# A change to a kernel

A Trainium2 kernel in Tile. Each change is traced through the code before it is run; then its result is given, and at the end why.

## The inputs

From the reference program:

~~~python
D_MODEL = 1024
BATCH = 1
SEQ = 256
DEPTH = 2
D_FF = 2816
FFN_HALF = 0.5
DN_HEAD_DIM = 128
DN_HEADS = D_MODEL // 128
DN_WIDTH = DN_HEADS * DN_HEAD_DIM
DN_CONV = 4
DN_CHUNK = 64
SB_HEAD_DIM = 128
SB_HEADS = D_MODEL // 128
SB_WIDTH = SB_HEADS * SB_HEAD_DIM
SB_BLOCK = 128
IN_SIZES = (3 * DN_WIDTH, DN_WIDTH, DN_HEADS, DN_HEADS, SB_WIDTH, SB_WIDTH, SB_WIDTH, D_MODEL, D_MODEL)
N_IN = 4 * DN_WIDTH + 2 * DN_HEADS + 3 * SB_WIDTH + 2 * D_MODEL
RMS_EPS = 1e-6
L2_EPS = 1e-6
GRID_W = 64
Q_BLOCK = 128
ROPE_THETA = 10000.0
EPS = 1e-6
MLA_HEADS = 6
MLA_NOPE = 64
MLA_ROPE = 32
MLA_V = 64
MLA_Q_RANK = 256
MLA_KV_RANK = 128
GQA_HEADS = 6
GQA_KV_HEADS = 2
GQA_DIM = 64
GMLP_GROUPS = 4
GMLP_DIM = 64
GMLP_CHUNK = 128
W_A = MLA_HEADS * MLA_V
W_B = GQA_HEADS * GQA_DIM
W_C = GMLP_GROUPS * GMLP_DIM
D_MIX = W_A + W_B + W_C
IN_SPLITS = (MLA_Q_RANK, MLA_KV_RANK, MLA_ROPE, W_B, GQA_KV_HEADS * GQA_DIM, GQA_KV_HEADS * GQA_DIM, 2 * W_C)
D_IN = 1568
MEM_HEADS = 4
def setup_inputs(seed=0):
    out = dict(first_inputs(seed))
    for name, value in second_inputs(seed + 1).items():
        if name != "x":
            out[name + "_2"] = value
    return out
def setup_inputs(seed=0):
    import zlib
    import numpy as np
    out = dict(_drawn_inputs(seed))
    spreads = {}
    factors = {'mla_q_norm_2': 3.368,
     'gqa_q_norm_2': 4.169,
     'gqa_k_norm_2': 4.681,
     'gmlp_v_norm_2': 3.744,
     'gmlp_b_s_2': 4.189,
     'mem_x_norm_2': 8.0,
     'mem_kv_norm_2': 8.0,
     'ffn_conv_b_2': 8.0}
    for name, (base, spread) in spreads.items():
        noise = np.random.default_rng([zlib.crc32(name.encode()), seed]).standard_normal(out[name].shape)
        drawn = base * np.exp(spread * noise) if base else spread * noise
        out[name] = __import__('jax').numpy.asarray(drawn.astype(out[name].dtype))
    for name, factor in factors.items():
        out[name] = (out[name] * factor).astype(out[name].dtype)
    return out
~~~

## The kernel

This version passes the check below. Parts that the changes do not touch are left out, as marked.

~~~python
import math
from contextlib import ExitStack, contextmanager
import numpy as np
import concourse.bass as bass
import concourse.tile as tile
from concourse import mybir
F32 = mybir.dt.float32
F32R = mybir.dt.float32r
BF16 = mybir.dt.bfloat16
AF = mybir.ActivationFunctionType
ALU = mybir.AluOpType
AX = mybir.AxisListType
PSUM = bass.MemoryType.PSUM
P = 128
S = 256
# ... lines 16 to 24 left out
class Clocked:
# ... lines 26 to 28 left out
        self.engine = getattr(net.tc.nc, name)
    def __getattr__(self, op):
        f = getattr(self.engine, op)
        def call(out, *args, **kw):
            r = f(out, *args, **kw)
            if op == "dma_start":
                s = self.net.cur
                s.time = max(s.time, self.net.clk["dma"] if self.name == "sync" else 0.0) + 2500.0
            else:
                n = 1
                for d in (args[0] if op == "tensor_reduce" else out).shape[1:]:
                    n *= d
                if op == "tensor_tensor_scan":
                    n *= 2
                fixed, rate = self.RATE[self.name]
                self.net.tick(self.name, fixed + n * rate)
            return r
        return call
class Engines:
    def __init__(self, net):
        self.scalar, self.vector, self.gpsimd, self.sync = (
            Clocked(net, n) for n in ("scalar", "vector", "gpsimd", "sync"))
        self.tensor = net.tc.nc.tensor
class Stream:
    def __init__(self, gen=None, group="", limit=99, time=0.0):
        self.gen, self.group, self.limit = gen, group, limit
        self.time, self.engine, self.done, self.wait = time, None, False, None
class Net:
    RAWS = 3
    SLOTS = 5
    LATENCY = 200.0
    AHEAD = 2
    def __init__(self, ctx, tc, a):
        self.tc, self.a = tc, a
        self.cur = Stream()
        self.clk = {"tensor": 0.0, "scalar": 0.0, "vector": 0.0, "gpsimd": 0.0, "dma": 0.0}
        self.gaps = {e: [] for e in self.clk}
        nc = self.nc = Engines(self)
        self.cp = ctx.enter_context(tc.tile_pool(name="cp", bufs=1))
        self.wp = ctx.enter_context(tc.tile_pool(name="wp", bufs=1))
        self.sp = ctx.enter_context(tc.tile_pool(name="sp", bufs=1))
        self.ps = ctx.enter_context(tc.tile_pool(name="ps", bufs=1, space=PSUM))
        self.n = 0
        self.streams = []
        self.raw_specs, self.parts = [], []
        self.raw_tiles, self.pairs = {}, {}
        self.raws_emitted = self.emitted = self.released = self.taken = 0
        tc.nc.scalar.preload_act_table_set("natural_log_exp_and_others")
        self.x = self.cp.tile([P, 2, D], F32, name="x")
        self.load_x(0)
        self.eps = self.cp.tile([P, 1], F32, name="eps")
        nc.vector.memset(self.eps, EPS)
        self.ones = self.cp.tile([P, P], F32, name="ones")
        nc.vector.memset(self.ones, 1.0)
    def load_x(self, t):
        for e in range(2):
            c = slice(e * 512, (e + 1) * 512)
            self.tc.nc.sync.dma_start(self.x[:, t, c], self.a["x"][0, t * P:(t + 1) * P, c])
    def const(self, name, shape):
        c = self.cp.tile(shape, F32, name=name)
        self.tc.nc.sync.dma_start(c, self.a[name])
        return c
# ... lines 91 to 97 stand in the diff
        self.ropeB = const("c_ropeB", [P, 2, 2, 32])
    def t(self, shape, tag, dt=F32, bufs=1, pool=None):
        self.n += 1
        pool = pool or (self.sp if tag in KEEP else self.lp)
        return pool.tile(shape, dt, tag=tag, name=f"{tag}_{self.n}", bufs=bufs)
    def acc(self):
        return self.t([P, 512], "acc", bufs=4, pool=self.ps)
    def pp(self):
        return self.t([P, 512], "pp", bufs=4, pool=self.ps)
    def tick(self, engine, ns):
        s = self.cur
        ready = s.time + (self.LATENCY if s.engine != engine else 0.0)
        s.engine = engine
        gaps = self.gaps[engine]
        while gaps and gaps[0][1] < self.clk["tensor"]:
            gaps.pop(0)
        for i, (a, b) in enumerate(gaps):
            start = max(a, ready)
            if start + ns <= b:
                s.time = start + ns
                gaps[i:i + 1] = [(x, y) for x, y in ((a, start), (s.time, b)) if y - x > 60.0]
                return
        start = max(self.clk[engine], ready)
        if engine != "tensor" and start - self.clk[engine] > 60.0:
            gaps.append((self.clk[engine], start))
        self.clk[engine] = s.time = start + ns
    @contextmanager
    def aside(self, time=None):
        old = self.cur
        self.cur = Stream(time=old.time if time is None else time)
        self.cur.engine = old.engine
        try:
            yield self.cur
        finally:
            self.cur = old
    def event(self):
        s = Stream(time=self.cur.time)
        s.engine, s.done = self.cur.engine, True
        return s
    def spawn(self, gen, group="", limit=99, first=False):
        s = Stream(gen, group, limit, self.cur.time)
        s.engine = self.cur.engine
        self.streams.insert(0 if first else len(self.streams), s)
        return s
    def ready(self, s):
        return s.time + (self.LATENCY if s.engine != "tensor" else 0.0)
    def blocked(self, s):
        if s.wait is not None and s.wait.done:
            if s.wait.time > s.time:
                s.time, s.engine = s.wait.time, s.wait.engine
            s.wait = None
        return s.wait is not None
    def step(self, s):
        old, self.cur = self.cur, s
        try:
            s.wait = next(s.gen)
        except StopIteration:
            s.done = True
        self.cur = old
    def drive(self, main):
        main = Stream(main, time=self.cur.time)
        while not main.done:
# ... lines 160 to 173 left out
            if s.done and s is not main:
                self.streams.remove(s)
        assert not self.streams
    def split(self, hi, lo, src):
        self.nc.scalar.activation(hi, src, AF.Copy)
        self.nc.vector.tensor_tensor(lo, src, hi.bitcast(F32), op=ALU.subtract)
    def plan(self, w, k0, kn, c0, c, by_col=False):
        r = len(self.raw_specs)
        self.raw_specs.append((w, k0, kn, c0, c, by_col))
        if by_col:
            cuts = [(slice(0, kn), slice(i, i + P)) for i in range(0, c, P)]
        else:
            kg = max(1, min(kn, 1024 // c))
            cuts = [(slice(i, min(i + kg, kn)), slice(0, c)) for i in range(0, kn, kg)]
        for i, q in enumerate(cuts):
            self.parts.append((r, q, i == len(cuts) - 1))
    def plan_rows(self, w, c0, c, kn=8, step=4):
        for k in range(0, kn, step):
            self.plan(w, k, min(step, kn - k), c0, c)
    def load(self):
        r = self.raws_emitted
        if r >= len(self.raw_specs):
            return
        w, k0, kn, c0, c, _ = self.raw_specs[r]
        raw = self.t([P, 2048], "raw", bufs=self.RAWS, pool=self.wp)[:, :kn * c].rearrange("p (k c) -> p k c", k=kn)
        self.clk["dma"] = max(self.clk["dma"], self.cur.time) + kn * c * 1.6
        self.tc.nc.sync.dma_start(raw, w[k0 * P:(k0 + kn) * P, c0:c0 + c].rearrange("(k p) c -> p k c", p=P))
        self.raw_tiles[r] = (raw, self.clk["dma"] + 2000.0)
        self.raws_emitted += 1
    def fill(self, upto=None):
        clk = self.clk
        with self.aside(0.0):
            while self.raws_emitted < min(self.RAWS, len(self.raw_specs)):
                self.load()
        while self.emitted < min(len(self.parts), self.released + self.SLOTS):
            r, (ks, cs), last = self.parts[self.emitted]
            raw, there = self.raw_tiles[r]
            now = clk["tensor"]
            soon = self.emitted - self.taken < (self.AHEAD if upto is None else upto)
            if not (soon and (upto or there <= now + 1000.0)) and max(clk["scalar"], clk["vector"], there) > now:
                break
            src = raw[:, ks, cs]
            k, m = src.shape[1], src.shape[2]
            hi, lo = (self.t([P, 1024], tag, F32R, bufs=self.SLOTS, pool=self.wp)[:, :k * m].rearrange(
                "p (k c) -> p k c", k=k) for tag in ("whi", "wlo"))
            with self.aside(max(there, now)):
                self.split(hi, lo, src)
                self.pairs[self.emitted] = (hi, lo, self.event())
                if last:
                    del self.raw_tiles[r]
                    self.load()
            self.emitted += 1
    def take(self):
        self.fill(1)
        hi, lo, ev = self.pairs.pop(self.taken)
        self.taken += 1
        yield ev
        return hi, lo
    def takes(self, n):
        pairs = []
        for _ in range(n):
            pairs.append((yield from self.take()))
        return pairs
    def release(self, n=1):
        self.released += n
    def mm(self, out, l, r, start=True, stop=True):
        n = 1
        for d in r.shape[1:]:
            n *= d
        self.nc.tensor.matmul(out, l, r, start=start, stop=stop)
        self.tick("tensor", max(n, 256) * 0.4180 if r.dtype == F32R else max(n, l.shape[-1]) * 1.70)
# ... lines 245 to 251 stand in the diff
        self.mm(out, l[1], r[0], False, stop)
    def cut(self, pair, k, c0, c):
        if isinstance(pair, list):
            return pair[k][0][:, c0:c0 + c], pair[k][1][:, c0:c0 + c]
        return pair[0][:, k, c0:c0 + c], pair[1][:, k, c0:c0 + c]
    def mmB(self, out, w, xT, kn=8):
        for k in range(kn):
            self.mm3(out, self.cut(w, k, 0, P), self.cut(xT, k, 0, S), k == 0, k == kn - 1)
            yield
    def projA(self, xT, n, done, kn=8, joins=None, bank=None, apart=False):
        apart = apart or joins is not None
        wt, ends, accs = [], [], []
        def product(t, k):
            self.mm3(accs[t], self.cut(xT, k, t * P, P), wt[k], k == 0, k == kn - 1)
        def weights():
            hi, lo = yield from self.take()
            wt.extend((hi[:, i], lo[:, i]) for i in range(hi.shape[1]))
            ends.append(len(wt) - 1)
        for t in range(2):
            if joins is not None:
                for j in joins[t]:
                    yield j
            accs.append((bank or self.acc)()[:, :n])
            for k in range(kn if apart else 0):
                if len(wt) <= k:
                    yield from weights()
                product(t, k)
                if t == 1 and k in ends:
                    self.release()
                yield
            if apart:
                with self.aside():
                    done(t, accs[t])
        if apart:
            return
        k = 0
        while k < kn:
            yield from weights()
            for t in range(2):
                for i in range(k, len(wt)):
                    product(t, i)
                    yield
                if len(wt) == kn:
                    if t == 1:
                        self.release()
                    with self.aside():
                        done(t, accs[t])
            if len(wt) < kn:
                self.release()
            k = len(wt)
    def bcast_load(self, src, n, tag, bufs=1):
        g = self.t([P, n], tag, bufs=bufs)
        self.tc.nc.sync.dma_start(g, src.rearrange("(o n) -> o n", o=1).to_broadcast([P, n]))
        return g
    def rstd(self, ss, n, tag, scale):
        nc = self.nc
        r = self.t([P, n], tag, bufs=2)
        nc.scalar.activation(r, ss, AF.Ln, bias=self.eps, scale=scale)
        nc.scalar.activation(r, r, AF.Exp, scale=-0.5)
        return r
    def norm_first(self, x):
        nc = self.nc
# ... lines 314 to 318 left out
    def norm(self, x, gain, out, ss=None):
        nc = self.nc
        if ss is None:
            ss = self.norm_first(x)
        junk = self.t([P, 512], "junk", BF16)
        with self.aside():
# ... lines 325 to 328 left out
            for e in range(2):
                c = slice(e * 512, (e + 1) * 512)
                nc.vector.tensor_tensor(out[:, c], x[:, c], gain[:, c], op=ALU.mult)
        self.cur.time, self.cur.engine = done.time, done.engine
# ... lines 333 to 335 left out
        with self.aside():
            nc.scalar.activation(out[:, 512:], out[:, 512:], AF.Copy, scale=r)
        nc.vector.tensor_scalar(out[:, :512], out[:, :512], r, None, op0=ALU.mult)
    def transpose_split(self, src, hi, lo, t, n=8, k0=0):
        for k in range(0, n, 4):
            m = min(4, n - k)
            p = self.pp()
            for j in range(m):
                self.tr(p[:, j * P:(j + 1) * P], src[:, (k + j) * P:(k + j + 1) * P])
            o = (slice(None), slice(k0 + k, k0 + k + m), slice(t * P, (t + 1) * P))
            self.split(hi[o], lo[o], p[:, :m * P].rearrange("p (j c) -> p j c", j=m))
    def norm_T(self, x, gain, t, out, ss=None, xs=None):
        if xs is None:
# ... lines 349 to 379 left out
    def softplus(self, y, n, tag, bufs=1):
# ... lines 381 to 399 left out
    def ffn(self, xT, half, nxt, conv=None):
        nc = self.nc
        NG = self.NG
        acc = [[self.acc() for _ in range(2)] for _ in range(2)]
        gt = self.t([P, 2, 512], "gt")
        cw_rows = None if conv is None else self.conv_rows(conv)
        yield from self.projA(xT, 512, lambda t, p: nc.scalar.activation(gt[:, t], p, AF.Copy),
                              joins=[[s] for s in self.nx_ready], bank=self.pp)
        cw = None if conv is None else self.conv_cols(cw_rows)
        def down(fg, h, wd, t, e):
            c = slice(e * 512, (e + 1) * 512)
# ... lines 411 to 436 left out
    def ffn_up(self, fg, xT, gt, cw):
# ... lines 438 to 440 left out
        def products():
            p = self.pp()[:, :S]
# ... lines 443 to 446 left out
        def gated(j, u):
            h = self.t([P, S], "h", bufs=2)
            if cw is not None:
# ... lines 450 to 453 left out
        if fg < self.NA:
            u = yield from products()
            for j in range(2):
                p = self.pp()[:, :S]
                for t in range(2):
                    c = (fg * 2 + j) * P
                    self.tr(p[:, t * P:(t + 1) * P], gt[:, t, c:c + P])
# ... lines 461 to 477 left out
    def gate(self, g, cw, ct):
        if cw is not None:
            g = self.conv3(g, cw, ct)
# ... lines 481 to 484 left out
    def conv3(self, src, cw, ct):
        nc = self.nc
        o = self.t([P, S], "gu", bufs=3)
        nc.scalar.activation(o, src, AF.Identity, bias=cw[:, 3, ct:ct + 1], scale=cw[:, 1, ct:ct + 1])
        nc.vector.scalar_tensor_tensor(o[:, 1:], src[:, :S - 1], cw[:, 0, ct:ct + 1], o[:, 1:],
                                       op0=ALU.mult, op1=ALU.add)
        nc.vector.scalar_tensor_tensor(o[:, :S - 1], src[:, 1:], cw[:, 2, ct:ct + 1], o[:, :S - 1],
                                       op0=ALU.mult, op1=ALU.add)
        return o
    def conv_rows(self, conv):
# ... lines 495 to 497 left out
        for i in range(2):
            rows = self.t([2 * nt, P], "cwrows", bufs=2)
            for j in range(2):
                src = w[2 * i + j] if 2 * i + j < 3 else b
                self.tc.nc.sync.dma_start(rows[j * nt:(j + 1) * nt, :], src.rearrange("(r c) -> r c", c=P))
            out.append(rows)
        return out
    def conv_cols(self, cw_rows):
        nt = 2 * DFF // P
        cw = self.t([P, 4, nt], "cw")
        for i, rows in enumerate(cw_rows):
            p = self.pp()
            self.tr(p[:, :2 * nt], rows)
# ... lines 511 to 540 left out
    def mixer(self, l, xT, nxt):
# ... lines 542 to 553 left out
        zs = [self.t([P, D], "zs", bufs=2) for _ in range(2)]
        ba = self.t([P, 2, 2, NH], "ba")
        og = ogain.unsqueeze(1).to_broadcast([P, NH, P])
        def z_chunk(c0, n, joins=None):
            def done(t, acc):
                m = min(n, D - c0)
                z = zs[t][:, c0:c0 + m]
                if m < n:
                    nc.scalar.activation(ba[:, t].rearrange("p a h -> p (a h)"), acc[:, m:n], AF.Copy)
# ... lines 563 to 576 left out
        ob = [self.t([P, 4, 2, S], "ob", F32R, bufs=2) for _ in range(2)]
        heads, sticks = [], []
        def dn_pair(hp):
            yield from heads[:max(0, 2 * hp - 2)]
            qkv = [(self.t([P, 2, S], "qk", bufs=4), self.t([P, S], "dv", bufs=4)) for _ in range(2)]
# ... lines 582 to 598 left out
        def sb_rows(scale):
            nT = self.t([P, 4, S], "s4", bufs=3)
            def rest(t, acc):
# ... lines 602 to 605 left out
                nc.vector.tensor_reduce(ss, n, axis=AX.X, op=ALU.add)
                r = self.rstd(ss, 4, "skr", 1.0 / P)
                nc.vector.tensor_tensor(n, av, r.unsqueeze(2).to_broadcast([P, 4, P]), op=ALU.mult)
                yield
                p = self.pp()
                for j in range(4):
                    self.tr(p[:, j * P:(j + 1) * P], n[:, j])
                nc.scalar.activation(nT[:, :, t * P:(t + 1) * P], p.rearrange("p (h t) -> p h t", h=4), AF.Copy,
# ... lines 614 to 617 left out
        def sb_half(e):
# ... lines 619 to 622 left out
            vs = []
            def vals(t, acc):
                nc.scalar.activation(v[:, t], acc, AF.Copy)
                vs.append(self.event())
            yield from self.projA(xT, 512, vals)
            with self.aside():
                for j in range(4):
                    gen = self.stick(qT[:, j], kT[:, j], v[:, :, j * P:(j + 1) * P], ob[e][:, j], ks + qs + vs)
                    sticks.append(self.spawn(gen, "stick", 2))
        def gate_b(e):
            c = slice(e * 512, (e + 1) * 512)
# ... lines 634 to 652 left out
        mT = [self.t([P, 4, 2, S], "ob", F32R, bufs=2) for _ in range(2)]
        trans = [[], []]
        def y_a(t, acc):
            c = slice(e * 512, (e + 1) * 512)
# ... lines 657 to 668 left out
        yield from self.out_proj(mTT, nxt, joins=trans)
    def decays(self, ba, alog, dtb, dv, joins):
# ... lines 671 to 674 left out
        nc.vector.tensor_tensor(y[:, 1], ba[:, :, 1], dtb.unsqueeze(1).to_broadcast([P, 2, NH]), op=ALU.add)
# ... lines 676 to 679 left out
        nc.vector.scalar_tensor_tensor(g, sp[:, 1], -1.0, alog.unsqueeze(1).to_broadcast([P, 2, NH]),
                                       op0=ALU.mult, op1=ALU.mult)
        yield
        p = self.pp()
        g2 = g.rearrange("p t h -> p (t h)")
        self.mm(p[:, :16], self.tri, g2)
        self.mm(p[:, 16:32], self.ones, g2)
# ... lines 687 to 689 left out
        nc.vector.tensor_tensor(e[:, 0], G[:, 0], sp[:, 0], op=ALU.subtract)
        nc.vector.tensor_copy(e[:, 1], G[:, 0])
        nc.vector.tensor_tensor(e[:, 2], G[:, 1], G[:, 0], op=ALU.subtract)
# ... lines 693 to 698 left out
        p = self.pp()
        self.tr(p[:32, :P], rows.rearrange("p h t a -> p (h t a)"))
# ... lines 701 to 710 left out
            nc.vector.tensor_scalar(nb, e[:, 0, 1], -1.0, None, op0=ALU.mult)
            nc.scalar.activation(beta, sp[:, 0], AF.Exp, scale=-1.0)
        dv.update(dram=dram, nG=nG, beta=beta, nb=nb, eG=e[:, 1, 1], ek=e[:, 2, 0])
    def decay_mats(self, h, dv):
        nc = self.nc
        E = self.t([P, 2, 2, P], "dE", bufs=8)
        nc.scalar.dma_start(E.rearrange("p t a i -> p (t a i)"),
                          dv["dram"][h].rearrange("(o n) -> o n", o=1).to_broadcast([P, 4 * P]))
        nc.gpsimd.tensor_tensor(E, E, self.dnmask.unsqueeze(1).to_broadcast([P, 2, 2, P]), op=ALU.add)
        for t in range(2):
            nc.scalar.activation(E[:, t], E[:, t], AF.Exp, bias=dv["nG"][:, t, h:h + 1])
        return E
    def dn_tap_rows(self, w):
        nt = 3 * D // P
        rows = self.t([4 * nt, P], "cwrows", bufs=1)
        self.tc.nc.sync.dma_start(rows, w.rearrange("i (r c) -> (i r) c", c=P))
        return rows
    def dn_taps(self, rows):
        nt = 3 * D // P
        p = self.pp()
        self.tr(p[:, :4 * nt], rows)
        taps = self.t([P, 4, nt], "taps")
        with self.aside():
            self.nc.vector.tensor_copy(taps.rearrange("p i r -> p (i r)"), p[:, :4 * nt])
        return taps
    def conv4(self, out, src, tap):
        nc = self.nc
        nc.scalar.activation(out, src, AF.Copy, scale=tap[:, 3:4])
        for s in (1, 2, 3):
            nc.vector.scalar_tensor_tensor(out[:, s:], src[:, :S - s], tap[:, 3 - s:4 - s], out[:, s:],
                                           op0=ALU.mult, op1=ALU.add)
    def delta(self, h, qk, v, dv, zs, z_done, oa):
        nc = self.nc
        yield dv["done"]
        with self.aside() as s:
            E = self.decay_mats(h, dv)
            E_done = self.event()
        beta = dv["beta"][:, :, h]
        p = self.pp()
        for i in range(2):
            for t in range(2):
                self.tr(p[:, (i * 2 + t) * P:(i * 2 + t + 1) * P], qk[:, 1 - i, t * P:(t + 1) * P])
        ss = self.t([P, 4], "dssq", bufs=4)
        junk = self.t([P, 512], "junk", BF16)[:, :P]
        for i in range(4):
            nc.scalar.activation(junk, p[:, i * P:(i + 1) * P], AF.Square, accum_out=ss[:, i:i + 1])
        rk = self.t([P, 2], "drk", bufs=4)
        nc.scalar.activation(rk, ss[:, :2], AF.Ln, bias=self.eps)
        nc.scalar.activation(rk, rk, AF.Exp, scale=-0.5)
        ob = self.t([P, 2], "dob", bufs=4)
        kt = [self.t([P, P], "dkt", bufs=6) for _ in range(2)]
        for t in range(2):
            nc.vector.tensor_scalar(kt[t], p[:, t * P:(t + 1) * P], rk[:, t:t + 1], None, op0=ALU.mult)
        with self.aside():
            nc.vector.tensor_scalar(ob, ss[:, 2:4], P * EPS, P * EPS * EPS, op0=ALU.mult, op1=ALU.add)
        yield
        p = self.pp()
        for t in range(2):
            self.tr(p[:, t * P:(t + 1) * P], kt[t])
        nc.scalar.activation(qk[:, 1], p[:, :S], AF.Copy)
        yield
        p = self.pp()
        for t in range(2):
# ... lines 774 to 796 stand in the diff
        bv = self.t([P, 2, P], "dbv", bufs=3)
        with self.aside():
            nc.vector.tensor_tensor(bv, p[:, :S].rearrange("p (t d) -> p t d", t=2),
# ... lines 800 to 840 stand in the diff
        with self.aside():
            nc.scalar.activation(vn[:, 0], p[:, :P], AF.Copy)
        yield
        p = self.pp()
        self.mm(p[:, :P], kt[0], vs)
        nc.scalar.activation(st, p[:, :P], AF.Copy)
        yield
# ... lines 848 to 854 stand in the diff
            nc.scalar.activation(o[:, 1], p[:, P:2 * P], AF.Copy, scale=dv["eG"][:, h:h + 1])
        yield
        p = self.pp()
        self.mm(p[:, :P], X[:, 1], r1)
        nc.scalar.activation(vn[:, 1], p[:, :P], AF.Copy)
        yield
        p = self.pp()
        for t in range(2):
            self.mm(p[:, t * P:(t + 1) * P], E[:, t, 0, :], vn[:, t])
        with self.aside():
            nc.scalar.activation(o[:, 0], p[:, :P], AF.Copy)
        nc.vector.tensor_tensor(o[:, 1], o[:, 1], p[:, P:2 * P], op=ALU.add)
        so = self.t([P, 2], "dss", bufs=3)
        r = self.t([P, 2], "dor", bufs=3)
        junk = self.t([P, 512], "junk", BF16)[:, :P]
        for t in range(2):
            nc.scalar.activation(junk, o[:, t], AF.Square, accum_out=so[:, t:t + 1])
            nc.scalar.activation(r[:, t:t + 1], so[:, t:t + 1], AF.Ln, bias=ob[:, t:t + 1], scale=1.0 / P)
        nc.scalar.activation(r, r, AF.Exp, scale=-0.5)
        yield z_done
        for t in range(2):
            nc.vector.scalar_tensor_tensor(o[:, t], o[:, t], r[:, t:t + 1], zs[t], op0=ALU.mult, op1=ALU.mult)
        yield
        p = self.pp()
        for t in range(2):
            self.tr(p[:, t * P:(t + 1) * P], o[:, t])
        T = self.t([P, 2, S], "dE", F32R, bufs=8)
        self.split(T[:, 0], T[:, 1], p[:, :S])
        oa[h] = (T[:, 0], T[:, 1])
    def stick(self, qT, kT, v, oT, joins):
        nc = self.nc
        yield from joins
        p = self.pp()
        self.mm(p[:, :P], qT[:, :P], kT[:, :P])
        self.mm(p[:, P:3 * P], qT[:, P:], kT)
        z = self.t([P, 3 * P], "sz", bufs=2)
        nc.vector.tensor_tensor(z, p[:, :3 * P], self.sbmask, op=ALU.add)
        sp = self.softplus(z, 3 * P, "ssp", bufs=2)
        R = self.t([P, 3 * P], "sR", bufs=2)
        for lo, hi in ((0, P), (P, 3 * P)):
            nc.vector.tensor_tensor_scan(R[:, lo:hi][:, ::-1], self.ones[:, 0:1].to_broadcast([P, hi - lo]),
                                         sp[:, lo:hi][:, ::-1], 0.0, op0=ALU.mult, op1=ALU.add)
        nc.vector.tensor_tensor(z, z, R, op=ALU.subtract)
        nc.scalar.activation(z, z, AF.Exp)
        yield
        p = self.pp()
        for i in range(3):
            self.tr(p[:, i * P:(i + 1) * P], z[:, i * P:(i + 1) * P])
        AT = self.t([P, 3 * P], "sR", bufs=2)
        nc.scalar.activation(AT, p[:, :3 * P], AF.Copy)
        yield
        p = self.pp()
        self.mm(p[:, :P], v[:, 0], AT[:, :P])
        self.mm(p[:, P:S], v[:, 0], AT[:, P:2 * P], True, False)
        self.mm(p[:, P:S], v[:, 1], AT[:, 2 * P:], False, True)
        self.split(oT[:, 0], oT[:, 1], p[:, :S])
    def scores(self, qT, kT, scale):
        nc = self.nc
        p = self.pp()
        for t in range(2):
            self.mm(p[:, t * S:(t + 1) * S], qT[:, t * P:(t + 1) * P], kT)
        m = self.t([P, 2], "am", bufs=4)
        nc.vector.tensor_reduce(m, p.rearrange("p (t s) -> p t s", t=2), axis=AX.X, op=ALU.max)
# ... lines 918 to 926 left out
    def keys_first(self, e):
        p = self.pp()
        for k in range(2):
            for t in range(2):
                self.tr(p[:, (k * 2 + t) * P:(k * 2 + t + 1) * P], e[:, t, k * P:(k + 1) * P])
        eT = self.t([P, 2, S], "aeT", bufs=3)
        self.nc.scalar.activation(eT.rearrange("p k t -> p (k t)"), p, AF.Copy)
        return eT
    def attend_tok(self, qT, kT, v, scale, y, joins):
# ... lines 936 to 940 left out
        p = self.pp()
        for t in range(2):
            for k in range(2):
                self.mm(p[:, t * 64:(t + 1) * 64], eT[:, k, t * P:(t + 1) * P], v(k), k == 0, k == 1)
        self.nc.vector.tensor_tensor(y, p[:, :P].rearrange("p (t d) -> p t d", t=2),
                                     r.unsqueeze(2).to_broadcast([P, 2, 64]), op=ALU.mult)
    def rope(self, dst, src, nh, n, tab):
        nc = self.nc
        sv, dv = (z.rearrange("p h (n two) -> p h n two", two=2) for z in (src, dst))
        c, s = (tab[:, i, :].unsqueeze(1).to_broadcast([P, nh, n]) for i in range(2))
        t1, t2 = (self.t([P, 512], "th512", bufs=2)[:, :nh * n * 2].rearrange(
            "p (two h n) -> p two h n", two=2, h=nh) for _ in range(2))
# ... lines 953 to 955 left out
        nc.vector.tensor_tensor(dv[:, :, :, 0], t1[:, 0], t2[:, 0], op=ALU.subtract)
        nc.vector.tensor_tensor(dv[:, :, :, 1], t1[:, 1], t2[:, 1], op=ALU.add)
    def seg_norm(self, dst, src, n, gain):
# ... lines 959 to 961 left out
        nc.scalar.activation(junk[:, :n], src, AF.Square, accum_out=ss)
        r = self.rstd(ss, 1, "nr", 1.0 / n)
        nc.vector.scalar_tensor_tensor(dst, src, r, gain, op0=ALU.mult, op1=ALU.mult)
# ... lines 965 to 973 left out
    def heads_T(self, srcs, w, dst, t, j0=0):
        p = self.pp()
        n = len(srcs)
        for j, src in enumerate(srcs):
            self.tr(p[:w, j * P:(j + 1) * P], src)
        self.nc.scalar.activation(dst[:w, j0:j0 + n, t * P:(t + 1) * P],
                                  p[:w, :n * P].rearrange("p (j c) -> p j c", j=n), AF.Copy)
# ... lines 981 to 1001 left out
    def mixer2(self, l, xT, nxt):
# ... lines 1003 to 1005 left out
        row = lambda k: g(k).rearrange("(o n) -> o n", o=1)
        ga = self.t([P, 384], "m2ga")
        sync.dma_start(ga[:, :256], row("mla_q_norm").to_broadcast([P, 256]))
        sync.dma_start(ga[:, 256:], row("mla_kv_norm").to_broadcast([P, 128]))
        gb = self.t([P, 2, 64], "m2gb")
        for i, k in enumerate(("gqa_q_norm", "gqa_k_norm")):
            sync.dma_start(gb[:, i, :], row(k).to_broadcast([P, 64]))
# ... lines 1013 to 1019 left out
        def unit_weights():
            p = self.pp()
            for i in range(4):
                self.tr(p[:, i * P:(i + 1) * P], ws[:, i, :])
            nc.scalar.activation(wsT.rearrange("p g q -> p (g q)"), p, AF.Copy)
            p = self.pp()
            self.tr(p[:, :4], bs)
# ... lines 1027 to 1030 left out
        def low_rank(t, acc):
# ... lines 1032 to 1035 left out
            nc.scalar.activation(kr, acc[:, 384:416], AF.Copy)
            yield
            self.transpose_split(c, cT[0], cT[1], t, n=3)
            self.rope(kpe[:, t].unsqueeze(1), kr.unsqueeze(1), 1, 16, self.ropeA[:, t])
# ... lines 1040 to 1045 left out
        def grouped(t, acc):
# ... lines 1047 to 1052 left out
            nc.vector.tensor_reduce(ss, n, axis=AX.X, op=ALU.add)
            r = self.rstd(ss, 8, "m2r", 1.0 / 64)
            nc.vector.tensor_tensor(n, av, r.unsqueeze(2).to_broadcast([P, 8, 64]), op=ALU.mult)
            nc.vector.tensor_tensor(n[:, :6], n[:, :6], gb[:, 0].unsqueeze(1).to_broadcast([P, 6, 64]), op=ALU.mult)
            nc.vector.tensor_tensor(n[:, 6:], n[:, 6:], gb[:, 1].unsqueeze(1).to_broadcast([P, 2, 64]), op=ALU.mult)
# ... lines 1058 to 1060 left out
            for i in range(2):
                nc.scalar.activation(kb[:, 2 * i:2 * i + 2], kr[:, i].unsqueeze(1).to_broadcast([P, 2, 64]), AF.Copy)
# ... lines 1063 to 1072 left out
        def vals(t, acc):
            nc.scalar.activation(vb[:, t].rearrange("p h d -> p (h d)"), acc[:, :P], AF.Copy)
# ... lines 1075 to 1091 left out
        def latent_q(e, t, acc):
            qa = self.t([P, 3, 96], "m2qa", bufs=4)
            nc.scalar.activation(qa.rearrange("p h d -> p (h d)"), acc[:, :288], AF.Copy)
# ... lines 1095 to 1097 left out
        def latent_kv(e, t, acc):
            ka = self.t([P, 3, 96], "m2ka", bufs=4)
            av = acc[:, :384].rearrange("p (h d) -> p h d", h=3)
            nc.scalar.activation(ka[:, :, :64], av[:, :, :64], AF.Copy)
            nc.vector.tensor_copy(ka[:, :, 64:], kpe[:, t].unsqueeze(1).to_broadcast([P, 3, 32]))
# ... lines 1103 to 1121 left out
        def unit(joins):
            yield from joins
            p = self.pp()
            for i in range(4):
                self.mm(p[:, i * P:(i + 1) * P], wsT[:, i], vv[:, :, i * 64:(i + 1) * 64])
# ... lines 1127 to 1143 left out
        yield from self.out_proj(yT, nxt, joins=yn)
# ... lines 1145 to 1153 left out
    def memory_keys(self):
        self.mK = self.t([P, 4, S], "mK")
        for h in range(4):
# ... lines 1157 to 1160 left out
            with self.aside():
                self.nc.scalar.activation(self.mK[:, h], p, AF.Copy)
    def memory(self, l, xT, nxt):
# ... lines 1164 to 1167 left out
        qs, vs = [], []
        def query(t, acc):
            q = self.t([P, 512], "th512", bufs=2)
            nc.scalar.activation(q, acc, AF.Copy)
            yield
            self.heads_T([q[:, j * P:(j + 1) * P] for j in range(4)], P, qT, t)
        def vals(t, acc):
            nc.scalar.activation(mV[:, t], acc, AF.Copy)
            vs[t].time, vs[t].engine, vs[t].done = self.cur.time, self.cur.engine, True
        def head(h):
# ... lines 1178 to 1183 left out
            yield from vs
            p = self.pp()
            for k in range(2):
                self.mm(p[:, :S], mV[:, k, h * P:(h + 1) * P], eT[:, k], k == 0, k == 1)
# ... lines 1188 to 1190 left out
        vs = [Stream(), Stream()]
# ... lines 1192 to 1209 left out
    def finish(self, gain_ap, out):
        first = [None, None]
        def last(t):
            xs = self.t([P, D], "xs")
            self.norm(self.x[:, t], self.gain, xs, first[t])
            for e in range(2):
                c = slice(e * 512, (e + 1) * 512)
# ... lines 1217 to 1226 left out
    def dump(self, out):
        def emit(t, e):
            c = slice(e * 512, (e + 1) * 512)
            self.tc.nc.sync.dma_start(out[0, t * P:(t + 1) * P, c], self.x[:, t, c])
        return emit
    GAINS = {"ffn1": "ffn1_norm", "mix": "mix_norm", "ffn2": "ffn2_norm", "mixb": "mix_norm_2",
             "mem": "mem_x_norm_2", "ffnb": "ffn_norm_2"}
    def run(self, stages, last):
        gain = lambda st: self.a[self.GAINS[st[:-1]]][int(st[-1])]
        for st in stages:
            self.plan_stage(st)
        first = self.next_norm(gain(stages[0]))
        for t in range(2):
            for e in range(2):
                with self.aside((3300.0, 4100.0, 6400.0, 7100.0)[2 * t + e]):
                    first(t, e)
            self.step(self.nx_ready[t])
            if t == 0:
                self.ident = self.const("c_ident", [P, P])
                self.load_x(1)
        self.clk["dma"] = 6500.0
        self.fill()
        self.late_consts()
        self.drive(self.main(stages, [self.next_norm(gain(st)) for st in stages[1:]] + [last]))
    def main(self, stages, nexts):
        scope = None
        for st, nxt in zip(stages, nexts):
            if not st.startswith("mem"):
                if scope is not None:
                    scope.__exit__(None, None, None)
                scope = self.tc.tile_pool(name="st_" + st, bufs=1)
                self.lp = scope.__enter__()
            yield from self.stage(st, nxt)
        while self.streams:
            yield self.streams[0]
        scope.__exit__(None, None, None)
    def plan_stage(self, st):
        a = self.a
        n, l = st[:-1], int(st[-1])
        if n in ("ffn1", "ffn2"):
            self.plan_ffn(a[n + "_w_in"][l], a[n + "_w_out"][l])
        elif n == "ffnb":
            self.plan_ffn(a["ffn_w_up_2"][l], a["ffn_w_down_2"][l])
        elif n == "mix":
            self.plan_mixer(a["w_in"][l], a["w_branch_a"][l], a["w_branch_b"][l], a["w_out"][l])
        elif n == "mixb":
            self.plan_mixer2(l)
        elif n == "mem":
            self.plan_memory(l)
    def stage(self, st, nxt):
        a = self.a
        n, l = st[:-1], int(st[-1])
        if n in ("ffn1", "ffn2"):
            yield from self.ffn(self.nx, 0.5, nxt)
        elif n == "ffnb":
            yield from self.ffn(self.nx, 1.0, nxt, conv=(a["ffn_conv_w_2"][l], a["ffn_conv_b_2"][l]))
        elif n == "mix":
            yield from self.mixer(l, self.nx, nxt)
        elif n == "mixb":
            yield from self.mixer2(l, self.nx, nxt)
        elif n == "mem":
            yield from self.memory(l, self.nx, nxt)
def consts():
# ... lines 1290 to 1297 stand in the diff
        t = np.arange(S)
        n = d // 4
        inv = f32(ROPE_THETA) ** (-np.arange(n, dtype=f32) / f32(n))
        ang = np.concatenate([(t // GRID_W).astype(f32)[:, None] * inv, (t % GRID_W).astype(f32)[:, None] * inv], axis=1)
        tab = np.stack([np.cos(ang), np.sin(ang)], axis=1).astype(f32)
        return np.ascontiguousarray(tab.reshape(2, P, 2, d // 2).transpose(1, 0, 2, 3))
    return {"c_ropeA": rope(32), "c_ropeB": rope(64), "c_ident": np.eye(P, dtype=f32), "c_dnmask": dnmask, "c_lvl": lvl,
            "c_tri": (j <= i).astype(f32), "c_sbmask": sbmask}
STAGES = ["ffn10", "mix0", "ffn20", "ffn11", "mix1", "ffn21", "mixb0", "mem0", "ffnb0", "mixb1", "mem1", "ffnb1"]
def network(tc, a, out):
    with ExitStack() as ctx:
        net = Net(ctx, tc, a)
        net.run(STAGES, net.finish(a["final_norm_2"], out))
_INS = [
    "x", "ffn1_norm", "ffn1_w_in", "ffn1_w_out", "mix_norm", "w_in", "dn_conv_w", "dn_a_log", "dn_dt_bias",
    "dn_out_norm", "sb_q_norm", "sb_k_norm", "w_branch_a", "w_branch_b", "w_out", "ffn2_norm", "ffn2_w_in",
    "ffn2_w_out", "mem_2", "mix_norm_2", "w_in_2", "mla_q_norm_2", "mla_w_uq_2", "mla_kv_norm_2", "mla_w_ukv_2",
    "gqa_q_norm_2", "gqa_k_norm_2", "gmlp_v_norm_2", "gmlp_w_s_2", "gmlp_b_s_2", "out_norm_2", "w_out_2",
    "mem_x_norm_2", "mem_kv_norm_2", "mem_w_q_2", "mem_w_kv_2", "mem_w_o_2", "ffn_norm_2", "ffn_w_up_2",
    "ffn_conv_w_2", "ffn_conv_b_2", "ffn_w_down_2", "final_norm_2",
]
def kernel(**inputs):
    import concourse.bacc as bacc
    from concourse.bass_utils import run_bass_kernel_spmd
    nc = bacc.Bacc("TRN2", target_bir_lowering=False, num_devices=1)
    data = {k: np.ascontiguousarray(inputs[k]) for k in _INS}
    data.update(consts())
    arrays, a = {}, {}
    for k, v in data.items():
        arrays["in_" + k] = v
        a[k] = nc.dram_tensor("in_" + k, v.shape, mybir.dt.from_np(v.dtype), kind="ExternalInput").ap()
    out = nc.dram_tensor("out_0", (1, S, D), F32, kind="ExternalOutput").ap()
    with tile.TileContext(nc) as tc:
        network(tc, a, out)
    r = run_bass_kernel_spmd(nc, [arrays], core_ids=[0])
    return r.results[0]["out_0"]
~~~

## The check

Each version is built for the chip and then run in the instruction-level simulator with its race detector on. The run must end, and the outputs must be finite and agree with the reference within bounds. A version can fail by a data race, a semaphore race, a deadlock, NaN or inf, wrong values, a read of memory that it has not written, or a refusal by the build. The simulator fills memory that was never written with NaN and refuses most reads of bytes that still belong to an earlier tile. Tile gives a tile its slot at its first write; tiles of one tag take their slots in the order in which the code first writes them, while other ready work may be reordered; a deadlock over slots is found when the kernel is built.

## Change 1, to the kernel above

~~~diff
--- before.py
+++ after.py
@@ -91,7 +91,7 @@
     def late_consts(self):
         const = self.const
         self.dnmask = const("c_dnmask", [P, 2, P])
-        self.lvl = const("c_lvl", [P, 7, P])
+        self.lvl = const("c_lvl", [P, 7, 64])
         self.tri = const("c_tri", [P, P])
         self.sbmask = const("c_sbmask", [P, 3 * P])
         self.ropeA = const("c_ropeA", [P, 2, 2, 16])
@@ -245,7 +245,7 @@
     def tr(self, out, src):
         k = src.shape[0]
         self.nc.tensor.transpose(out, src, self.ident[:k, :k])
-        self.tick("tensor", 109.0)
+        self.tick("tensor", 0.84 * max(k, src.shape[-1]))
     def mm3(self, out, l, r, start, stop):
         self.mm(out, l[0], r[0], start, False)
         self.mm(out, l[0], r[1], False, False)
@@ -774,23 +774,27 @@
             self.mm(p[:, t * S:(t + 1) * S], qk[:, 1, t * P:(t + 1) * P], qk[:, 0:2, t * P:(t + 1) * P])
         yield E_done
         nc.vector.tensor_tensor(E, E, p.rearrange("p (t a i) -> p t a i", t=2, a=2), op=ALU.mult)
+        lo, hi = slice(0, 64), slice(64, P)
+        LT = E[:, :, 1, lo]
+        nc.vector.tensor_copy(LT[hi], E[hi, :, 1, hi])
         def level(lv):
-            ct = self.t([P, 2, P], "dct", bufs=5)
-            nc.vector.tensor_tensor(ct, E[:, :, 1, :], self.lvl[:, lv].unsqueeze(1).to_broadcast([P, 2, P]),
-                                    op=ALU.mult)
+            ct = self.t([P, 2, 64], "dct", bufs=5)
+            nc.vector.tensor_tensor(ct, LT, self.lvl[:, lv].unsqueeze(1).to_broadcast([P, 2, 64]), op=ALU.mult)
             return ct
-        Dm = self.t([P, 2, P], "dD", bufs=3)
-        XU = self.t([P, 2, 2, P], "dXU", bufs=3)
+        def blocks(out, l, r=None):
+            for t in range(2):
+                for b in (lo, hi):
+                    self.mm(out[b, t], l[b, t], self.ident[b, b] if r is None else r[b, t])
+        Dm = self.t([P, 2, 64], "dD", bufs=3)
+        XU = self.t([P, 2, 2, 64], "dXU", bufs=3)
         X, U = XU[:, 0], XU[:, 1]
-        halves = lambda z: z.rearrange("p (t i) -> p t i", t=2)
         ct = level(0)
-        nc.vector.tensor_tensor(X, self.ident.unsqueeze(1).to_broadcast([P, 2, P]), ct, op=ALU.subtract)
+        nc.vector.tensor_tensor(X, self.lvl[:, 6].unsqueeze(1).to_broadcast([P, 2, 64]), ct, op=ALU.subtract)
         ct = level(1)
         yield
-        p = self.pp()
-        for t in range(2):
-            self.tr(p[:, t * P:(t + 1) * P], X[:, t])
-        nc.scalar.activation(Dm, halves(p[:, :S]), AF.Copy)
+        p = self.pp()[:, :P].rearrange("p (t i) -> p t i", t=2)
+        blocks(p, X)
+        nc.scalar.activation(Dm, p, AF.Copy)
         p = self.pp()
         for t in range(2):
             self.tr(p[:, t * P:(t + 1) * P], v[:, t * P:(t + 1) * P])
@@ -800,41 +804,41 @@
                                     beta.unsqueeze(2).to_broadcast([P, 2, P]), op=ALU.mult)
         for lv in range(1, 6):
             yield
-            p = self.pp()
-            for t in range(2):
-                self.mm(p[:, S + t * P:S + (t + 1) * P], ct[:, t], Dm[:, t])
-                if lv > 1:
-                    self.tr(p[:, t * P:(t + 1) * P], Dm[:, t])
+            p = self.pp()[:, :S].rearrange("p (a t i) -> p a t i", a=2, t=2)
+            blocks(p[:, 1], ct, Dm)
             if lv > 1:
-                nc.scalar.activation(XU.rearrange("p a t i -> p (a t i)"), p, AF.Copy)
+                blocks(p[:, 0], Dm)
+                nc.scalar.activation(XU, p, AF.Copy)
             else:
-                nc.scalar.activation(U, halves(p[:, S:]), AF.Copy)
+                nc.scalar.activation(U, p[:, 1], AF.Copy)
             if lv < 5:
                 with self.aside():
                     ct = level(lv + 1)
             yield
-            p = self.pp()
-            for t in range(2):
-                self.mm(p[:, t * P:(t + 1) * P], X[:, t], U[:, t])
-            nc.vector.tensor_tensor(Dm, Dm, halves(p[:, :S]), op=ALU.subtract)
-        yield
-        lo, hi = slice(0, 64), slice(64, P)
-        p = self.pp()
-        for t in range(2):
-            self.mm(p[hi, S + t * 64:S + (t + 1) * 64], E[lo, t, 1, hi], Dm[lo, t, lo])
-            self.tr(p[:, t * P:(t + 1) * P], Dm[:, t])
+            p = self.pp()[:, :P].rearrange("p (t i) -> p t i", t=2)
+            blocks(p, X, U)
+            nc.vector.tensor_tensor(Dm, Dm, p, op=ALU.subtract)
+        X = self.t([P, 2, P], "dX", bufs=3)
+        nc.gpsimd.memset(X[hi, :, lo], 0.0)
+        yield
+        p = self.pp().rearrange("p (a t i) -> p a t i", a=2, t=2)
+        for t in range(2):
+            self.mm(p[hi, 1, t, lo], E[lo, t, 1, hi], Dm[lo, t])
+            for b in (lo, hi):
+                self.mm(p[b, 0, t, b], Dm[b, t], self.ident[b, b])
         with self.aside():
-            nc.vector.tensor_copy(U[hi, :, lo], p[hi, S:S + P].rearrange("p (t i) -> p t i", t=2))
-        nc.scalar.activation(X, halves(p[:, :S]), AF.Copy)
-        yield
-        p = self.pp()
-        for t in range(2):
-            self.mm(p[lo, t * 64:(t + 1) * 64], U[hi, t, lo], X[hi, t, hi])
-        nc.vector.tensor_tensor(X[lo, :, hi], X[lo, :, hi], p[lo, :P].rearrange("p (t i) -> p t i", t=2),
-                                op=ALU.subtract)
-        yield
-        vn = self.t([P, 2, P], "dct", bufs=5)
-        vs, st = Dm[:, 0], Dm[:, 1]
+            nc.scalar.activation(X[lo, :, lo], p[lo, 0, :, lo], AF.Copy)
+        nc.vector.tensor_copy(X[hi, :, hi], p[hi, 0, :, hi])
+        nc.scalar.activation(U[hi], p[hi, 1, :, lo], AF.Copy)
+        yield
+        p = self.pp()[:, :P].rearrange("p (t i) -> p t i", t=2)
+        for t in range(2):
+            self.mm(p[lo, t], U[hi, t], X[hi, t, hi])
+        nc.vector.tensor_scalar(X[lo, :, hi], p[lo], -1.0, None, op0=ALU.mult)
+        yield
+        vn = self.t([P, 2, P], "dvn", bufs=3)
+        flat = XU.rearrange("p a t i -> p (a t i)")
+        vs, st, r1 = flat[:, :P], flat[:, P:], Dm.rearrange("p t i -> p (t i)")
         p = self.pp()
         self.mm(p[:, :P], X[:, 0], bv[:, 0])
         nc.vector.tensor_scalar(vs, p[:, :P], dv["ek"][:, h:h + 1], None, op0=ALU.mult)
@@ -848,7 +852,6 @@
         p = self.pp()
         for i in range(2):
             self.mm(p[:, i * P:(i + 1) * P], qk[:, 1 - i, P:], st)
-        r1 = self.t([P, 2, P], "dct", bufs=5)[:, 0]
         o = v.rearrange("p (t d) -> p t d", t=2)
         nc.vector.scalar_tensor_tensor(r1, p[:, :P], dv["nb"][:, h:h + 1], bv[:, 1], op0=ALU.mult, op1=ALU.add)
         with self.aside():
@@ -1290,8 +1293,9 @@
     j, i = np.arange(P)[:, None], np.arange(P)[None, :]
     f32 = np.float32
     dnmask = np.stack([np.where(i >= j, 0.0, NEG), np.where(i > j, 0.0, NEG)], axis=1).astype(f32)
-    lvl = np.stack([((i // (2 * s) == j // (2 * s)) & (i % (2 * s) >= s) & (j % (2 * s) < s))
-                    for s in (1, 2, 4, 8, 16, 32, 64)], axis=1).astype(f32)
+    c = np.arange(64)[None, :]
+    lvl = np.stack([((c // (2 * s) == j % 64 // (2 * s)) & (c % (2 * s) >= s) & (j % (2 * s) < s))
+                    for s in (1, 2, 4, 8, 16, 32)] + [c == j % 64], axis=1).astype(f32)
     neg = np.where(i < j, 0.0, NEG)
     sbmask = np.concatenate([neg, np.zeros((P, P)), neg], axis=1).astype(f32)
     def rope(d):
~~~

### Trace

1. The diff, hunk by hunk.
- `c_lvl` shrinks to [P, 7, 64].
- `tr`: cost estimate only.
- `delta`, first part: `LT` is a view of `E`, with one VectorE copy inside `E`; `dct`, `dD` become [P, 2, 64], `dXU` [P, 2, 2, 64]; new `blocks` issues 64x64 matmuls into a `pp` tile; X starts from `lvl[:, 6]`.
- Level loop uses `blocks`; new tags `dX` and `dvn` (bufs=3), a GpSimd memset; `vs`, `st` alias `XU`, `r1` aliases `Dm`.
- The `r1` allocation from `dct` goes.
- `consts`: six level masks of width 64 and a stacked identity.

2. Shapes of the constant. `c` is [1, 64], `j` is [128, 1], so each mask is [128, 64]; seven stacked on axis 1 give [128, 7, 64], matching the tile. `j % 64 // (2 * s)` parses as `(j % 64) // (2 * s)`. Since 2s divides 64, `j % (2 * s)` is unchanged for the high rows. Row 70, s=2: block 6//4 = 1, 70 % 4 = 2, no entry; the old mask had none either. Index 6 changes meaning; `level` is called with 0, 1 and `lv + 1` up to 5, so the old s=64 mask has no printed reader.

3. The copy `tensor_copy(LT[hi], E[hi, :, 1, hi])`. Source: partitions 64-127, columns 64-127 of slot a=1. Destination: same partitions, columns 0-63. The ranges are disjoint, both operands start at partition 64. The overwritten block lies where i < j, masked by `NEG`, so zero. Is it read later as zero? Apart from the reads of `LT` in `level`, which want the copied values, the later reads are `E[lo, t, 1, hi]` and `E[:, t, 0, :]`; neither touches it. `LT[lo]` is the low diagonal block, written by the multiply before. `LT` is fully written.

4. Arithmetic of `blocks`. `mm(out, l, r)` computes l.T @ r. With `r` None, `l[b, t].T @ ident[b, b]` is the block transpose. The old matrices were block diagonal in 64-blocks through level 5, so `ct.T @ Dm` and `X.T @ U` split exactly. At lv=1 only `p[:, 1]` is written and only it is read. At lv=2..5 both halves are written before `activation(XU, p)`. Each matmul has start=True and stop=True, so none relies on accumulation bits; clearing bits leaves data in place.

5. Tile positions in `blocks`. For b=lo: `l`, `r` start at SBUF partition 0, K=64, output at PSUM partition 0: row tile 0, column tile 0. For b=hi: operands at partition 64, output at partition 64: row tile 64, column tile 64. Order: (t0,lo), (t0,hi), (t1,lo), (t1,hi). All land in one `pp` tile, [P, 512] fp32, 2 KiB per partition, one bank. Do different row tiles collide? The Trainium skill, "PSUM — Partial Sum Buffer", reports the measured collision for different row tiles writing one bank x quadrant. Here row tile 0 writes quadrants 0-1 and row tile 64 writes quadrants 2-3. By the measured rule these are disjoint. The same text quotes AWS more broadly: different row tiles cannot access the same bank at once. On that wider reading `blocks` already conflicts; on the narrower it closes.

6. The off-diagonal step, run by hand:
`self.mm(p[hi, 1, t, lo], E[lo, t, 1, hi], Dm[lo, t])` then `self.mm(p[b, 0, t, b], Dm[b, t], self.ident[b, b])`.
- t=0, first: operands at partition 0 (row tile 0), output partitions 64-127, columns 256-319.
- t=0, b=lo: row tile 0, partitions 0-63, columns 0-63.
- t=0, b=hi: row tile 64, partitions 64-127, columns 64-127.
- t=1, first: row tile 0, partitions 64-127, columns 384-447.
- t=1, b=lo: row tile 0, partitions 0-63, columns 128-191.
- t=1, b=hi: row tile 64, partitions 64-127, columns 192-255.

The third and fourth are adjacent, use different row tiles, and write quadrants 2-3 of the same bank. The first and third do likewise. The sixth follows the fourth with only the fifth between.

7. What orders them? All six read `E`, `Dm`, `ident`, which are ready before the first; the outputs are disjoint columns, so there is no data dependency between them. Tile gives two TensorE instructions queue order only, which does not cover row tiles. The Trainium skill, "TensorE: Matmul & The Clock Gate", says matmuls start and end in program order, but that those on distinct row groups run concurrently, a few ns apart. Each is 64 fp32 columns wide, so the writes overlap in time. No wait is printed between them. In the old code the neighbours of the row-tile-0 matmul were full 128-row transposes, which occupy every row group and so were no second row tile. The change creates two row tiles writing one bank x quadrant, unordered: a PSUM bank conflict under either reading of step 5.

8. Evacuation of that bank. ScalarE reads `p[lo, 0, :, lo]`, VectorE `p[hi, 0, :, hi]`, ScalarE `p[hi, 1, :, lo]`; all were written in step 6. Different engines on one PSUM tile are serialised by Tile. The next pair, `mm(p[lo, t], U[hi, t], X[hi, t, hi])`, uses row tile 64 twice, so no conflict.

9. Writers of the new `X`. `X[hi, :, lo]` memset on GpSimd in SBUF, legal; `X[lo, :, lo]` ScalarE; `X[hi, :, hi]` VectorE; `X[lo, :, hi]` from `-1.0 * p[lo]`, equal to the old 0 minus p. Four quarters are covered before `X[:, 0]` is read. The name `X` is rebound after the loop; `blocks(p, X, U)` takes it as an argument, so the loop sees the old view.

10. Aliases. `vs` is 128 columns over old X, `st` over U; U's last read is the matmul of step 8, before `st` is written. `r1` overwrites all of `Dm` after its last read in step 6. `vn[:, 0]` and `vn[:, 1]` are written before the final matmul. All are in-tile dependencies that Tile tracks.

11. Space per partition. Old: `dct` 5 KiB, `dD` 3, `dXU` 6, `lvl` 3.5, total 17.5. New: 2.5, 1.5, 3, `dX` 3, `dvn` 3, `lvl` 1.75, total 14.75. It shrinks.

12. Slots. `dX` and `dvn` have three slots, as `dD`, `dXU`, `dbv`, which are held as long by each head. The spawn limit of `delta` streams and `drive` are left out, so the effect of the new `tr` estimate on interleaving cannot be traced. The printed lines show no cycle.

13. Weighing. Values, shapes, initialisation and space close. The remaining fault is the unordered pair of row tiles in one PSUM bank: possible already in the first `blocks(p, X)`, and certain on every schedule at step 6, where bank and quadrants coincide. A slot deadlock is possible only through unseen lines and ranks lower. The forecast is a PSUM bank conflict reported as a race.

Verdict before the run: it fails with a data race (chance of passing: 17 in 100).

### Result

The version failed with a data race.

~~~text
PsumBankConflict: PSUM bank conflict (core 0): PE WRITE(pp_513_3058) and the earlier PE WRITE(pp_513_3058) both use PSUM bank 7, partitions 64-95, and nothing orders them: the earlier instruction is PE instruction #1810 and engine PE is only synchronized with PE instructions through #1800. PSUM collision: two Tensor Engine matmuls from different row tiles (stationary operands at SBUF partitions 0 and 64, tiling mode 64x64) write the same PSUM bank quadrant (partitions 64-127 and 64-127) without ordering. The PE array runs different row tiles of one tiling mode concurrently; on trn2 this is NRT error 1004 (PSUM_COLLISION) at 4 or more fp32 columns per matmul and silently wrong sums at 1-2 columns.
Prior Instruction I-3059 :  PE Matmult wait:S[DVE_49]>=273 out=[dt.float32@pp_513_3058_set+33024:[[512, 64], [1, 64]]] in=[dt.float32@dD_446_2769_set:[[128, 64], [1, 64]], dt.float32@dE_423_2676_set+192:[[512, 64], [1, 64]]] start_tensor_calc=True stop_tensor_calc=True tile_size=(64, 64) tile_position=(0, 64) 
Current Instruction I-3061 :  PE Matmult out=[dt.float32@pp_513_3058_set+32832:[[512, 64], [1, 64]]] in=[dt.float32@c_ident_93_set+8256:[[128, 64], [1, 64]], dt.float32@dD_446_2769_set+8192:[[128, 64], [1, 64]]] start_tensor_calc=True stop_tensor_calc=True tile_size=(64, 64) tile_position=(64, 64) 
~~~

## Trying a fix

Step 7 already found this fault. I-3059 is step 6's first matmul, t=0, `dE` and `dD`, offset 33024 = 64*512+256, position (0, 64). I-3061 is its third, offset 32832 = 64*512+64, position (64, 64). Each row tile needs its own `pp` tile for partitions 64-127.

~~~diff
--- before.py
+++ after.py
@@ -822,13 +822,16 @@
         nc.gpsimd.memset(X[hi, :, lo], 0.0)
         yield
-        p = self.pp().rearrange("p (a t i) -> p a t i", a=2, t=2)
-        for t in range(2):
-            self.mm(p[hi, 1, t, lo], E[lo, t, 1, hi], Dm[lo, t])
+        p = self.pp()[:, :P].rearrange("p (t i) -> p t i", t=2)
+        for t in range(2):
+            self.mm(p[hi, t], E[lo, t, 1, hi], Dm[lo, t])
+        with self.aside():
+            nc.scalar.activation(U[hi], p[hi], AF.Copy)
+        p = self.pp()[:, :S].rearrange("p (t i) -> p t i", t=2)
+        for t in range(2):
             for b in (lo, hi):
-                self.mm(p[b, 0, t, b], Dm[b, t], self.ident[b, b])
+                self.mm(p[b, t, b], Dm[b, t], self.ident[b, b])
         with self.aside():
-            nc.scalar.activation(X[lo, :, lo], p[lo, 0, :, lo], AF.Copy)
-        nc.vector.tensor_copy(X[hi, :, hi], p[hi, 0, :, hi])
-        nc.scalar.activation(U[hi], p[hi, 1, :, lo], AF.Copy)
+            nc.scalar.activation(X[lo, :, lo], p[lo, :, lo], AF.Copy)
+        nc.vector.tensor_copy(X[hi, :, hi], p[hi, :, hi])
         yield
         p = self.pp()[:, :P].rearrange("p (t i) -> p t i", t=2)
~~~

The cross products now fill one `pp` tile from row tile 0 alone. In the second, row tile 0 writes partitions 0-63 and row tile 64 writes 64-127, the pattern of `blocks`. Every written region is read before its slot returns, so reuse is ordered. The new risk is one more `pp` allocation per head among four slots, but the first tile's evacuation does not depend on the second. Values are unchanged; a later hidden fault remains possible and weighs little. Chance of passing: 87 in 100.

The patched version passed the check.

The run confirms that separating the off-diagonal product from the transposes clears the reported conflict and that one more `pp` allocation per head brings no slot deadlock; the patched version was not run on a chip. The patch cures the fault for t=0 and t=1 alike. It gives up only the single bank shared by the six matmuls and adds no wait between the two row tiles. Its second tile still holds writes of two row tiles in one bank, in different quadrants, as `blocks` does; that is clear by the measured rule and not by the wider wording quoted in step 5.

## Why change 1 failed

The rule that decides is in the Trainium skill, "PSUM — Partial Sum Buffer": TensorE writes from different row tiles of one tiling mode into one bank × quadrant collide unless something orders them, and queue order does not.

Before the change the off-diagonal matmul shared its bank only with full 128-row transposes, so no second 64x64 row tile wrote those quadrants.

A chip would be harmed: that page reports error 1004 at 4 or more fp32 columns, and these matmuls write 64.

The trace in hindsight. Steps 6 and 7 decided it, with the first and third matmuls and the missing wait between them.

The doubt of steps 5 and 13, that `blocks` already conflicts, is settled for the simulator: the failing run got past those matmuls and the patched version keeps `blocks` and passes; on a chip, not run. Step 12 rested on left-out `drive` and spawn lines; neither build raised a slot deadlock. The t=1 pairs were not reached in the failing run; the patch separates them too.

To carry over. When full 128-row matmuls or transposes are replaced by 64-row ones, list each matmul's operand start partition and output partitions per PSUM tile. Two different row tiles of one tiling mode writing the same quadrant of one bank need separate PSUM tiles or an ordering wait or explicit drain between them.
